# A change to a kernel

A Trainium2 kernel in Tile. Each change is traced through the code before it is run; then its result is given, and at the end why.

## The inputs

From the reference program:

~~~python
D_MODEL = 1024
BATCH = 1
SEQ = 256
DEPTH = 2
N_MIXERS = 2
Q_BLOCK = 128
ROPE_THETA = 10000.0
NORM_EPS = 1e-6
DIFF_HEAD_DIM = 64
DIFF_HEADS = D_MODEL // (2 * DIFF_HEAD_DIM)
DIFF_QK_WIDTH = DIFF_HEADS * 2 * DIFF_HEAD_DIM
DIFF_V_DIM = 2 * DIFF_HEAD_DIM
DIFF_V_WIDTH = DIFF_HEADS * DIFF_V_DIM
MLA_NOPE = 128
MLA_ROPE = 64
MLA_QK_DIM = MLA_NOPE + MLA_ROPE
MLA_V = 128
MLA_HEADS = D_MODEL // MLA_V
MLA_Q_LORA = 3 * D_MODEL // 8
MLA_KV_LORA = D_MODEL // 4
MLA_A_WIDTH = MLA_Q_LORA + MLA_KV_LORA + MLA_ROPE
N_GROUPS = 8
EXPERTS_PER_GROUP = 8
N_EXPERTS = N_GROUPS * EXPERTS_PER_GROUP
TOP_K = 2
EXPERT_FF = D_MODEL // 4
DEPTH_2 = 1
HEAD_DIM = 64
N_HEADS_SWA = D_MODEL // (2 * HEAD_DIM)
N_KV_SWA = max(1, N_HEADS_SWA // 4)
N_HEADS_FOX = D_MODEL // (2 * HEAD_DIM)
WINDOW = 128
BLOCK = 128
D_FF = ((8 * D_MODEL // 3 + 127) // 128) * 128
CONV_WIDTH = 3
EPS = 1e-6
NEG = -1e30
Q_A = N_HEADS_SWA * HEAD_DIM
KV_A = N_KV_SWA * HEAD_DIM
F_B = N_HEADS_FOX
def setup_inputs(seed=0):
    out = dict(first_inputs(seed))
    for name, value in second_inputs(seed + 1).items():
        if name != "x":
            out[name + "_2"] = value
    return out
def setup_inputs(seed=0):
    import zlib
    import numpy as np
    out = dict(_drawn_inputs(seed))
    spreads = {}
    factors = {'diff_lambda_k2': 4.106,
     'mla_q_a_norm': 5.603,
     'mla_kv_a_norm': 2.992,
     'mla_q_norm': 7.694,
     'mla_k_norm': 5.313,
     'moe_b_group': 3.882,
     'moe_b_expert': 3.93,
     'b_ada_2': 3.371,
     'g_attn_2': 7.717,
     'b_f_2': 3.42,
     'sinks_2': 170.309,
     'g_mlp_2': 4.803,
     'conv_b_2': 8.0}
    for name, (base, spread) in spreads.items():
        noise = np.random.default_rng([zlib.crc32(name.encode()), seed]).standard_normal(out[name].shape)
        drawn = base * np.exp(spread * noise) if base else spread * noise
        out[name] = __import__('jax').numpy.asarray(drawn.astype(out[name].dtype))
    for name, factor in factors.items():
        out[name] = (out[name] * factor).astype(out[name].dtype)
    return out
~~~

## The kernel

This version passes the check below. Parts that the changes do not touch are left out, as marked.

~~~python
import math
from contextlib import ExitStack
import concourse.bass as bass
import concourse.tile as tile
from concourse import mybir
from concourse.bass import ds, ts
from concourse._compat import with_exitstack
F32 = mybir.dt.float32
F32R = mybir.dt.float32r
I32 = mybir.dt.int32
AF = mybir.ActivationFunctionType
ALU = mybir.AluOpType
AX = mybir.AxisListType
ET = mybir.EngineType
PSUM = bass.MemoryType.PSUM
P = 128
T = 2
D = 1024
KD = 8
EPS = 1e-6
NEG = -1e30
BIG = 1000.0
CAP = 32
REGIONS = 16
FF2 = 2816
NFF = 22
D_IN = 2312
C_ID, C_MASK, C_ROPE, C_US, C_UI, C_IOTA, C_DIST, C_N = 0, 128, 512, 768, 896, 1024, 1064, 1448
ROWS = (("attn_norm", 16), ("ffn_norm", 16), ("g_attn_2", 8), ("g_mlp_2", 8), ("c_2", 8), ("diff_subln", 1),
        ("mla_q_a_norm", 3), ("mla_kv_a_norm", 2), ("mla_q_nope", 1), ("mla_k_nope", 1))
BCS = (("lq1", 64), ("lk1", 64), ("lq2", 64), ("lk2", 64), ("dq", 64), ("dk", 64), ("mq", 64), ("mk", 64),
       ("rb0", 72), ("rb1", 72), ("bf", 8), ("sinks", 8))
def offsets(table):
    o, n = {}, 0
    for name, k in table:
        o[name] = n
        n += k
    return o, n
VR, NROWS = offsets(ROWS)
BC, NBC = offsets(BCS)
def dram(ap, offset, dims):
    return bass.AP(tensor=ap.tensor, offset=ap.offset + offset, ap=dims)
def view(t, shape):
    v = t[:, :math.prod(shape)]
    if len(shape) == 2:
        v = v.rearrange("p (a b) -> p a b", a=shape[0])
    elif len(shape) == 3:
        v = v.rearrange("p (a b c) -> p a b c", a=shape[0], b=shape[1])
    elif len(shape) == 4:
        v = v.rearrange("p (a b c d) -> p a b c d", a=shape[0], b=shape[1], c=shape[2])
    return v
class Regions:
    def __init__(self, nc, pool, plan):
        self.nc, self.pool, self.plan = nc, pool, plan
        self.free = list(range(REGIONS))
        self.keep = 0
        self.spare, self.turn = [], 0
        self.loaded = 0
        self.tiles = {}
    def _tile(self, i, dt):
        return self.pool.tile([P, 2048], dt, tag=f"R{i}", name=f"R{i}")
    def take(self, shape, dt=F32):
        i = self.free.pop(0)
        self.keep = max(0, self.keep - 1)
        return view(self._tile(i, dt), shape), i
    def give(self, *ids):
        self.free.extend(ids)
        self.fill()
    def pieces(self, n):
        if n:
            self.spare = [self.free.pop(0) for _ in range(n)]
            self.turn = n + 1
            self.keep = max(0, self.keep - n)
        else:
            ids, self.spare = self.spare, []
            self.give(*ids)
    def pair(self):
        n = len(self.spare)
        self.turn = (self.turn + 1) % (n + 2)
        return self._tile(self.spare[self.turn], F32R) if self.turn < n else None
    def want(self, n):
        self.keep = n
        self.fill()
    def fill(self):
        while self.loaded < len(self.plan) and len(self.free) > self.keep:
            key, shape, src = self.plan[self.loaded]
            i = self.free.pop(0)
            v = view(self._tile(i, F32), shape)
            if len(src) == 1:
                self.nc.sync.dma_start(v, src[0])
            else:
                for sub, s in src:
                    self.nc.sync.dma_start(v[sub], s)
            self.tiles[key] = (v, i)
            self.loaded += 1
    def get(self, key):
        return self.tiles[key][0]
    def done(self, *keys):
        for key in keys:
            self.free.append(self.tiles.pop(key)[1])
        self.fill()
def ada_pieces(part):
    if part < 2:
        return [(("ada", part, k), k, 1, 2048 * part, 2048) for k in range(8)]
    return [(("ada", part, k), k, 2, 1024 * part, 1024) for k in range(0, 8, 2)]
def ada_plan(a, add, parts):
    for s in parts:
        for key, k, nk, c0, n in ada_pieces(s):
            add(key, (nk, n), dram(a["w_ada_2"], k * P * 6144 + c0, [[6144, P], [P * 6144, nk], [1, n]]))
            yield
    while True:
        yield
def moe_plan(a, add, i):
    E1 = 1024 * 256
    every = slice(None)
    add(("wr", i), (8, 72),
        ((every, every, slice(0, 8)), dram(a["moe_w_group"], i * D * 8, [[8, P], [1024, 8], [1, 8]])),
        ((every, every, slice(8, 72)), dram(a["moe_w_expert"], i * D * 64, [[64, P], [8192, 8], [1, 64]])))
    def down(g):
        base = (i * 64 + 4 * g) * E1
        for c in range(4):
            h, k = divmod(c, 2)
            add(("moe", i, g, "d", c), (4, 512),
                dram(a["moe_w_down"], base + k * 1024 + h * 512, [[2048, P], [E1, 4], [1, 512]]))
    for g in range(16):
        base = (i * 64 + 4 * g) * E1
        for c in range(4):
            for nm, w in (("g", a["moe_w_gate"]), ("u", a["moe_w_up"])):
                add(("moe", i, g, nm, c), (4, 512), dram(w, base + c * 512, [[2048, P], [E1, 4], [1, 512]]))
            if c == 1 and g:
                down(g - 1)
    down(15)
def make_plan(a, stop):
    plan = []
    def add(key, shape, *src):
        plan.append((key, shape, src))
    def rows(name, w, ncol, k0, nk, c0, nc_):
        add(name, (nk, nc_), dram(w, k0 * P * ncol + c0, [[ncol, P], [P * ncol, nk], [1, nc_]]))
    for hf in range(2):
        for nm, base in (("q", 0), ("k", 1024), ("v", 2048)):
            for kh in range(2):
                rows(("diff", nm, hf, kh), a["diff_w_in"], 3072, 4 * kh, 4, base + 512 * hf, 512)
    ada = ada_plan(a, add, (0,))
    for _ in range(8):
        next(ada)
    for kh in range(4):
        rows(("diff_out", kh), a["diff_w_out"], 1024, 2 * kh, 2, 0, 1024)
    moe_plan(a, add, 0)
    for j, c0, n in ((1, 384, 320), (0, 0, 384)):
        for kh in range(2):
            rows(("mla_a", j, kh), a["mla_w_a"], 704, 4 * kh, 4, c0, n)
    for i in range(2):
        rows(("kvb", i), a["mla_w_kvb"], 2048, 0, 2, 1024 * i, 1024)
        for j in range(2):
            rows(("qb", 2 * i + j), a["mla_w_qb"], 1536, 0, 3, 384 * (2 * i + j), 384)
    for kh in range(4):
        rows(("mla_out", kh), a["mla_w_out"], 1024, 2 * kh, 2, 0, 1024)
    moe_plan(a, add, 1)
    w = a["w_in_2"]
    every = slice(None)
    ada = ada_plan(a, add, (1, 4))
    for kh in range(2):
        add(("mix", "kv", kh), (4, 264),
            ((every, every, slice(0, 256)),
             dram(w, 4 * kh * P * D_IN + 512, [[D_IN, P], [P * D_IN, 4], [1, 256]])),
            ((every, every, slice(256, 264)),
             dram(w, 4 * kh * P * D_IN + 2304, [[D_IN, P], [P * D_IN, 4], [1, 8]])))
    for nm, base in (("qa", 0), ("qb", 768), ("kb", 1280), ("vb", 1792)):
        for kh in range(2):
            rows(("mix", nm, kh), w, D_IN, 4 * kh, 4, base, 512)
            next(ada)
            next(ada)
    for kh in range(4):
        rows(("mix_out", kh), a["w_out_2"], 1024, 2 * kh, 2, 0, 1024)
    ada = ada_plan(a, add, (5,))
    for _ in range(4):
        next(ada)
    for i in range(11):
        rows(("up", 0, i), a["w_up_2"], 2 * FF2, 0, 8, 256 * i, 256)
        rows(("up", 1, i), a["w_up_2"], 2 * FF2, 0, 8, FF2 + 256 * i, 256)
        rows(("down", i), a["w_down_2"], 1024, 2 * i, 2, 0, 1024)
    ends = {1: ("diff_out", 3), 2: ("moe", 0, 15, "d", 3), 3: ("mla_out", 3), 4: ("moe", 1, 15, "d", 3),
            5: ("mix_out", 3)}
    if stop in ends:
        last = [i for i, pl in enumerate(plan) if pl[0] == ends[stop]][0]
        plan = plan[:last + 1]
    return plan
def staged(n, *stages):
    for step in range(n + len(stages) - 1):
        for s in reversed(range(len(stages))):
            if stages[s] is not None and 0 <= step - s < n:
                stages[s](step - s)
@with_exitstack
def tile_model(ctx: ExitStack, tc: tile.TileContext, a: dict, out: bass.AP, stop: int = 6):
    nc = tc.nc
    V, S, G, PE = nc.vector, nc.scalar, nc.gpsimd, nc.tensor
    cp = ctx.enter_context(tc.tile_pool(name="cp", bufs=1))
    sp = ctx.enter_context(tc.tile_pool(name="sp", bufs=1))
    rp = ctx.enter_context(tc.tile_pool(name="rp", bufs=1))
    pp = ctx.enter_context(tc.tile_pool(name="pp", bufs=1, space=PSUM))
    ctx.enter_context(tc.manual_schedule(engines={ET.SP}))
    def sb(shape, tag, bufs=1, dt=F32):
        return sp.tile(shape, dt, tag=tag, name=tag, bufs=bufs)
    def t2(shape):
        return view(sp.tile([P, 512], F32, tag="t2", name="t2", bufs=5), shape)
    def t15():
        return sp.tile([P, 384], F32, tag="t15", name="t15", bufs=8)
    def t1(shape, dt=F32):
        return view(sp.tile([P, 256], dt, tag="t1", name="t1", bufs=9), shape)
    def t4(shape, dt=F32):
        return view(sp.tile([P, 1024], dt, tag="t4", name="t4", bufs=4), shape)
    def phase(*shapes):
        room, o, out = sp.tile([P, 1152], F32, tag="phase", name="phase", bufs=1), 0, []
        for shape in shapes:
            out.append(view(room[:, o:], shape))
            o += math.prod(shape)
        assert o <= 1152
        return out
    def junk(shape):
        return view(sp.tile([P, 512], F32, tag="junk", name="junk", bufs=1), shape)
    def mm_ps():
        return pp.tile([P, 512], F32, tag="mm", name="mm", bufs=3)
    def ad_ps():
        return pp.tile([P, 512], F32, tag="ad", name="ad", bufs=1)
    turn = [0]
    def acc_ps(four):
        turn[0] = (turn[0] + 1) % 4
        return ad_ps() if four and turn[0] == 0 else mm_ps()
    def token_accs():
        return [[mm_ps(), mm_ps()], [mm_ps(), ad_ps()]]
    def sc_ps():
        return pp.tile([P, 512], F32, tag="sc", name="sc", bufs=2)
    def at_ps():
        return pp.tile([P, 512], F32, tag="at", name="at", bufs=2)
    x = cp.tile([P, T, D], F32, tag="x", name="x")
    for t in range(T):
        nc.sync.dma_start(x[:, t, :], dram(a["x"], t * P * D, [[D, P], [1, D]]))
    con = cp.tile([P, C_N], F32, tag="con", name="con")
# ... lines 239 to 241 left out
    bcs = cp.tile([P, NBC], F32, tag="bcs", name="bcs")
    ffng = cp.tile([P, 2, 8], F32, tag="ffng", name="ffng")
    reg = Regions(nc, rp, make_plan(a, stop))
    reg.want(REGIONS - 3)
    nc.sync.dma_start(con[:, C_MASK:C_N], a["c_pack"][:, C_MASK:C_N])
    nc.sync.dma_start(bcs, dram(a["p_bc"], 0, [[0, P], [1, NBC]]))
    nc.sync.dma_start(ffng, a["p_ffn"])
    reg.want(9)
    ident = con[:, C_ID:C_ID + P]
    cmask = con[:, C_MASK:C_MASK + 128]
# ... lines 252 to 257 left out
    def bc(name, n):
        return bcs[:, BC[name]:BC[name] + n]
    one = cp.tile([P, 1], F32, tag="one", name="one")
    V.memset(one, 1.0)
    ones = one.to_broadcast([P, P])
    def exp_log():
        S.preload_act_table_set("natural_log_exp_and_others")
# ... lines 265 to 267 left out
    vT = cp.tile([P, NROWS], F32, tag="vT", name="vT")
    V.tensor_copy(vT, pt[:, :NROWS])
    def vcol(nm, n, off=0):
        return vT[:, VR[nm] + off:VR[nm] + off + n]
    def rsqrt(y, u):
        shp = list(y.shape)
        a1 = sp.tile(shp, F32, tag="rs_a", name="rs_a", bufs=4)
        S.activation(a1, u, AF.Ln)
        S.activation(y, a1, AF.Exp, scale=-0.5)
        a2 = sp.tile(shp, F32, tag="rs_b", name="rs_b", bufs=4)
        V.tensor_tensor(a2, y, y, op=ALU.mult)
        V.scalar_tensor_tensor(a2, a2, -0.5, u, op0=ALU.mult, op1=ALU.mult)
        V.scalar_tensor_tensor(y, a2, 1.5, y, op0=ALU.add, op1=ALU.mult)
    def row_norm():
        ss = sb([P, T], "ms_ss", 2)
        S.activation(t4((D,)), x[:, 0, :], AF.Square, accum_out=ss[:, 0:1])
        V.tensor_tensor_reduce(out=t4((D,)), in0=x[:, 1, :], in1=x[:, 1, :], scale=1.0, scalar=0.0,
                               op0=ALU.mult, op1=ALU.add, accum_out=ss[:, 1:2])
        u = sb([P, T], "ms_u", 2)
        V.tensor_scalar(u, ss, 1.0 / D, EPS, op0=ALU.mult, op1=ALU.add)
        rs = sb([P, T], "rs", 2)
        rsqrt(rs, u)
        return u, rs
    fence = []
    def behind_fence():
        order = ExitStack()
        for ins in fence:
            order.enter_context(tc.issue_after(ins))
        return order
    def row_inverse(t):
        s = sb([P, 2], "ri_s", 2)
        for hf in range(2):
            S.activation(junk((512,)), x[:, t, ts(hf, 512)], AF.Square, accum_out=s[:, hf:hf + 1])
        u = sb([P, 1], "ri_u", 2)
        V.tensor_scalar(u, s[:, 0:1], 1.0 / D, EPS, op0=ALU.mult, op1=ALU.add)
        V.scalar_tensor_tensor(u, s[:, 1:2], 1.0 / D, u, op0=ALU.mult, op1=ALU.add)
        r = sb([P, 1], "ri_r", 2)
        rsqrt(r, u)
        return r
    def split(w):
        shape = tuple(w.shape[1:])
        room = reg.pair()
        if room is None:
            hi, lo = t4(shape, F32R), t4(shape, F32R)
        else:
            hi, lo = view(room[:, 0:1024], shape), view(room[:, 1024:2048], shape)
        with behind_fence():
            S.activation(hi, w, AF.Copy)
            V.tensor_tensor(lo, w, hi.bitcast(F32), op=ALU.subtract)
        return hi, lo
    def split_to(hi, lo, src, scale=None):
        if scale is None:
            first = S.activation(hi, src, AF.Copy)
            V.tensor_tensor(lo, src, hi.bitcast(F32), op=ALU.subtract)
        else:
            first = S.activation(hi, src, AF.Copy, scale=scale)
            V.scalar_tensor_tensor(lo, src, scale, hi.bitcast(F32), op0=ALU.mult, op1=ALU.subtract)
        return first.ins
    def mm3(acc, lt, rt, start, stop, **kw):
        PE.matmul(acc, lhsT=lt[0], rhs=rt[0], start=start, stop=False, **kw)
        PE.matmul(acc, lhsT=lt[0], rhs=rt[1], start=False, stop=False, **kw)
        PE.matmul(acc, lhsT=lt[1], rhs=rt[0], start=False, stop=stop, **kw)
    cs = cp.tile([P, 8], F32, tag="cs", name="cs")
    ca = vcol("c_2", 8)
    S.activation(cs, ca, AF.Exp, scale=-1.0)
    V.tensor_scalar(cs, cs, 1.0, None, op0=ALU.add)
    V.reciprocal(cs, cs)
    V.tensor_tensor(cs, cs, ca, op=ALU.mult)
    modT = cp.tile([P, 6, 8], F32, tag="modT", name="modT")
    garow = cp.tile([P, 512], F32, tag="garow", name="garow")
    class Ada:
        def __init__(self, *parts, room=ad_ps):
            self.todo = [(s, pc) for s in parts for pc in ada_pieces(s)]
            self.room = room
        def step(self, n=1):
            for s, (key, k0, nk, _, ncol) in self.todo[:n]:
                if k0 == 0:
                    self.acc = self.room()
                w, m = reg.get(key), ncol // 4
                with behind_fence():
                    for k in range(nk):
                        for j in range(4):
                            PE.matmul(self.acc[32 * j:32 * j + 32, 0:m],
                                      lhsT=cs[:, k0 + k:k0 + k + 1].to_broadcast([P, 32]),
                                      rhs=w[:, k, m * j:m * j + m], start=(k0 + k == 0), stop=(k0 + k == 7))
                reg.done(key)
                if k0 + nk == 8:
                    self.finish(s, m)
# ... lines 356 to 378 left out
        for hf in range(2):
# ... lines 380 to 388 left out
    def transposed(src, evac):
        for kp in range(4):
            pt = sc_ps() if kp % 2 else at_ps()
            for k2 in range(2):
                for t in range(T):
                    tr = PE.transpose(pt[:, 256 * k2 + 128 * t:256 * k2 + 128 * t + 128], src(t, 2 * kp + k2), ident)
            for k2 in range(2):
                evac(2 * kp + k2, pt[:, ts(k2, 256)])
        return tr.ins
    def gained_hT(src, gain, shift=None):
        hi, r0 = reg.take((KD, 256), F32R)
        lo, r1 = reg.take((KD, 256), F32R)
        def ev(k, ps):
            if shift is None:
                split_to(hi[:, k, :], lo[:, k, :], ps, gain[:, k:k + 1])
            else:
                m = t1((256,))
                V.tensor_scalar(m, ps, gain[:, k:k + 1], shift[:, k:k + 1], op0=ALU.mult, op1=ALU.add)
                split_to(hi[:, k, :], lo[:, k, :], m)
        return (hi, lo), (r0, r1), transposed(src, ev)
# ... lines 409 to 446 left out
    def add_to_x(accs, gate=None):
        for t in range(T):
            for hf in range(2):
                xs = x[:, t, ts(hf, 512)]
                if gate is None:
                    V.tensor_tensor(xs, xs, accs[t][hf], op=ALU.add)
                else:
                    tmp = t2((512,))
                    V.tensor_tensor(tmp, accs[t][hf], gate[hf], op=ALU.mult)
                    V.tensor_tensor(xs, xs, tmp, op=ALU.add)
    def rope_tables(rt, gq, gk):
        for i, nm in enumerate((gq, gk)):
            g = bc(nm, 64)
            for t in range(T):
                G.tensor_tensor(rt[:, i, t, 0, :], ropec[:, t, 0, :], g, op=ALU.mult)
                G.tensor_tensor(rt[:, i, t, 1, 0:32], ropec[:, t, 1, 0:32], g[:, 32:64], op=ALU.mult)
                G.tensor_tensor(rt[:, i, t, 1, 32:64], ropec[:, t, 1, 32:64], g[:, 0:32], op=ALU.mult)
    def rope(dst, src, rt, i, t, n):
        ta = t2((n, 64))
        tb = t2((n, 64))
        V.tensor_tensor(ta, src, rt[:, i, t, 0:1, :].to_broadcast([P, n, 64]), op=ALU.mult)
        for hf in range(2):
            V.tensor_tensor(tb[:, :, 32 * hf:32 * hf + 32], src[:, :, 32 - 32 * hf:64 - 32 * hf],
                            rt[:, i, t, 1:2, 32 * hf:32 * hf + 32].to_broadcast([P, n, 32]), op=ALU.mult)
        G.tensor_tensor(dst, ta, tb, op=ALU.add)
    def softmax_scores(ps, dst, m0, m1, maxes):
        V.tensor_tensor_reduce(out=dst[:, 0:128], in0=ps[:, 0:128], in1=m0, scale=1.0, scalar=-3.0e38,
                               op0=ALU.add, op1=ALU.max, accum_out=maxes[0])
        V.tensor_tensor_reduce(out=dst[:, 128:384], in0=ps[:, 128:384], in1=m1, scale=1.0, scalar=-3.0e38,
                               op0=ALU.add, op1=ALU.max, accum_out=maxes[1])
    QT = ((0, slice(0, 128)), (1, slice(128, 384)))
    def probsT(pc):
        pt = at_ps()
        for b in range(3):
            PE.transpose(pt[:, ts(b, P)], pc[:, ts(b, P)], ident)
        pT = t15()
        S.activation(pT, pt[:, 0:384], AF.Copy)
        return pT
# ... lines 485 to 508 left out
    cT = cp.tile([P, 4, 44], F32, tag="cT", name="cT")
    def conv_columns():
        cw = t1((2, P))[0:88]
        G.dma_start(cw, a["p_conv"])
        pt = at_ps()
        for j in range(2):
            PE.transpose(pt[:, 88 * j:88 * j + 88], cw[:, j, :], ident[0:88, 0:88])
        S.activation(cT, pt[:, 0:176].rearrange("p (a b) -> p a b", a=4), AF.Copy)
    lam_init = 0.8 - 0.6 * math.exp(-0.3 * 0)
    def diff_attention():
# ... lines 519 to 524 left out
        V.tensor_scalar(epsp, u, EPS, None, op0=ALU.mult)
        def factors():
            lt = t1((2, 64))
            ls = sb([P, 2], "ls")
            nlam = sb([P, 1], "nlam")
            V.tensor_tensor(lt[:, 0, :], bc("lq1", 64), bc("lk1", 64), op=ALU.mult)
            V.tensor_tensor(lt[:, 1, :], bc("lq2", 64), bc("lk2", 64), op=ALU.mult)
            V.tensor_reduce(ls, lt, axis=AX.X, op=ALU.add)
            S.activation(ls, ls, AF.Exp)
            V.scalar_tensor_tensor(nlam, ls[:, 1:2], -lam_init, ls[:, 0:1], op0=ALU.add, op1=ALU.subtract)
            sub8 = sb([P, 1], "sub8")
            V.tensor_scalar(sub8, vcol("diff_subln", 1), 1.0 - lam_init, None, op0=ALU.mult)
            return nlam, sub8
        nlam, sub8 = factors()
        vreg, rv = reg.take((2, T, 512))
        held = [rv]
        oT = None
        state = {}
        for hf in range(2):
# ... lines 544 to 546 left out
            for n_, nm in enumerate("qk"):
                dst = qkreg[:, n_].rearrange("p t (g d) -> p t g d", g=8)
                sums = sb([P, T, 8], "sums" + nm, 2)
                def ev(t, ps, n_=n_, dst=dst, sums=sums):
                    pv = ps.rearrange("p (g d) -> p g d", g=8)
                    sq = t2((8, 64))
                    S.activation(sq, pv, AF.Square)
                    V.tensor_reduce(sums[:, t, :], sq, axis=AX.X, op=ALU.add)
                    rope(dst[:, t], pv, rt, n_, t, 8)
# ... lines 556 to 570 left out
            def evv(t, ps, v=v):
                S.activation(v[:, t, :], ps, AF.Copy, scale=rs[:, t:t + 1])
# ... lines 573 to 591 left out
                nm_ = sb([P, T, 2], "nm", 3)
# ... lines 593 to 632 left out
            def stage_c(hh, hf=hf):
                o, ro = state[hh]
                for t in range(T):
                    V.tensor_scalar(o[:, t, :], o[:, t, :], ro[:, t:t + 1], None, op0=ALU.mult)
                pt = at_ps()
                for t in range(T):
                    PE.transpose(pt[:, ts(t, P)], o[:, t, :], ident)
                h = 4 * hf + hh
                split_to(oT[0][:, h, :], oT[1][:, h, :], pt[:, 0:256], sub8)
# ... lines 642 to 648 left out
    def moe(i, held):
        reg.want(1)
        reg.give(*held)
        xT = [t4((4, 256)) for _ in range(2)]
        def ev(k, ps):
            dst = xT[k // 4][:, k % 4, :]
            if k % 2:
                S.activation(dst, ps, AF.Copy)
            else:
                V.tensor_copy(dst, ps)
# ... lines 659 to 664 left out
        for t in range(T):
            for k in range(KD):
                PE.matmul(plv[:, t, :], lhsT=xT[k // 4][:, k % 4, ts(t, P)], rhs=wr[:, k, :],
                          start=(k == 0), stop=(k == KD - 1))
        lg, em, sel, rk, wf = phase((T, 72), (T, 8, 8), (T, 64), (T, 64), (T, 64))
        for t in range(T):
            V.scalar_tensor_tensor(lg[:, t, :], plv[:, t, :], rs[:, t:t + 1], bc(f"rb{i}", 72),
# ... lines 672 to 680 left out
        def b8(z):
            return z.to_broadcast([P, T, 8])
        def first_max(src, tag):
            mx = sb([P, T, 1], tag + "mx")
            V.tensor_reduce(mx, src, axis=AX.X, op=ALU.max)
            eq = sb([P, T, 8], tag + "eq")
            V.tensor_tensor(eq, src, b8(mx), op=ALU.is_equal)
            V.scalar_tensor_tensor(eq, eq, -100.0, io8b, op0=ALU.mult, op1=ALU.add)
            mi = sb([P, T, 1], tag + "mi")
            V.tensor_reduce(mi, eq, axis=AX.X, op=ALU.min)
            oh = sb([P, T, 8], tag + "oh")
            V.tensor_tensor(oh, eq, b8(mi), op=ALU.is_equal)
            return mx, oh
# ... lines 694 to 701 left out
        V.scalar_tensor_tensor(e2, o1, NEG, e1, op0=ALU.mult, op1=ALU.add)
        m2, o2 = first_max(e2, "b")
        o12 = sb([P, T, 8], "o12")
        V.tensor_tensor(o12, o1, o2, op=ALU.add)
# ... lines 706 to 714 left out
        PE.matmul(pc[:, 0:64], lhsT=ones, rhs=sel[:, 1, :], start=False, stop=True)
        V.scalar_tensor_tensor(rk, sel, -BIG, pk[:, 0:128].rearrange("p (t e) -> p t e", t=2),
                               op0=ALU.mult, op1=ALU.add)
        def combine():
            ge = sb([P, T, 8], "ge")
            V.tensor_tensor(ge, gl, b8(gmx), op=ALU.subtract)
            S.activation(ge, ge, AF.Exp)
            gs = sb([P, T, 1], "gs")
            V.tensor_reduce(gs, ge, axis=AX.X, op=ALU.add)
            ed = sb([P, T, 1], "ed")
            V.tensor_tensor(ed, m2, m1, op=ALU.subtract)
            S.activation(ed, ed, AF.Exp)
            w1 = sb([P, T, 1], "w1")
            V.scalar_tensor_tensor(w1, ed, 1.0, gs, op0=ALU.add, op1=ALU.mult)
            V.reciprocal(w1, w1)
            w2 = sb([P, T, 1], "w2")
            V.tensor_tensor(w2, ed, w1, op=ALU.mult)
            ow = sb([P, T, 8], "ow")
            V.tensor_tensor(ow, o1, b8(w1), op=ALU.mult)
            ow2 = sb([P, T, 8], "ow2")
            V.tensor_tensor(ow2, o2, b8(w2), op=ALU.mult)
            V.tensor_tensor(ow, ow, ow2, op=ALU.add)
            for t in range(T):
                V.tensor_tensor(wf[:, t].rearrange("p (g e) -> p g e", g=8),
                                goh[:, t, :, None].to_broadcast([P, 8, 8]),
                                ow[:, t, None, :].to_broadcast([P, 8, 8]), op=ALU.mult)
            cmx = sb([1, 16], "cmx")
            V.tensor_reduce(cmx, pc[0:1, 0:64].rearrange("p (g e) -> p g e", g=16), axis=AX.X, op=ALU.max)
            cnt = sb([1, 16], "cnt", 1, I32)
            V.tensor_copy(cnt, cmx)
            return cnt
        sl4 = iota[:, 0:32][:, None, :].to_broadcast([P, 4, 32])
        reg.done(("wr", i))
        ovx = [t2((4, P)) for _ in range(2)]
        ovy = [sp.tile([P, 512], F32R, tag="t2", name="t2", bufs=5) for _ in range(2)]
# ... lines 750 to 752 left out
        ov4 = [t15() for _ in range(4)]
        r2 = sb([P, T, 4], "r2")
        def one_hot(rks, ov=False):
            gm = view(ov4[0], (T, 4, 32)) if ov else t1((T, 4, 32))
            for t in range(T):
                V.tensor_tensor(gm[:, t], sl4, rks[:, t, :, None].to_broadcast([P, 4, 32]), op=ALU.is_equal)
            return gm
        def gather_half(gm, xg, hb):
            pg = sc_ps()
            for k4 in range(4):
                for t in range(T):
                    PE.matmul(pg[:, ts(k4, P)], lhsT=h[:, t, 4 * hb + k4, :], rhs=gm[:, t].rearrange("p a b -> p (a b)"),
                              start=(t == 0), stop=(t == 1))
            V.tensor_tensor(xg[hb], pg.rearrange("p (k n) -> p k n", k=4),
                            gain[:, 4 * hb:4 * hb + 4, None].to_broadcast([P, 4, P]), op=ALU.mult)
        def slots():
            xg = t4((KD, P))
            return [xg[:, 0:4, :], xg[:, 4:8, :]]
        def gather(rks, ov=False):
            gm = one_hot(rks, ov)
            xg = ovx if ov else slots()
            for hb in range(2):
                gather_half(gm, xg, hb)
            return gm, xg
        def scatter_matrix(g, gm, ov=False):
            gw = view(ov4[1], (T, 4, 32)) if ov else t1((T, 4, 32))
            for t in range(T):
                V.tensor_tensor(gw[:, t], gm[:, t], wf[:, t, 4 * g:4 * g + 4, None].to_broadcast([P, 4, 32]),
                                op=ALU.mult)
            ptr = at_ps()
            for t in range(T):
                PE.transpose(ptr[:, ts(t, P)], gm[:, t].rearrange("p a b -> p (a b)"), ident)
            for t in range(T):
                PE.matmul(ptr[:, 256:257], lhsT=gw[:, t].rearrange("p a b -> p (a b)"), rhs=one,
                          start=(t == 0), stop=(t == 1))
            sc = ovs if ov else t1((256,), F32R)
            S.activation(sc, ptr[:, 0:256], AF.Copy)
            ws = ovw1 if ov else sb([P, 1], "ws", 2)
            V.tensor_copy(ws, ptr[:, 256:257])
            return sc, ws
        def gate_up_chunk(g, pgu, xg, c):
            for nm, co in (("g", 0), ("u", 256)):
                w = reg.get(("moe", i, g, nm, c))
                for kk in range(2):
                    for j in range(4):
                        gate_up_mm(pgu, xg, 2 * c + kk, j, co, w[:, j, ts(kk, 256)])
        def gate_up(g, xg, ov=False):
            pgu = ad_ps()
            for c in range(4):
                gate_up_chunk(g, pgu, xg, c)
            return hidden_T(hidden(pgu, ov), ov)
        def gate_up_mm(pgu, xg, k, j, co, w):
            PE.matmul(pgu[32 * j:32 * j + 32, co:co + 256], lhsT=xg[k // 4][:, k % 4, 32 * j:32 * j + 32], rhs=w,
                      start=(k == 0 and co == 0), stop=(k == 7), skip_group_check=True)
        def hidden(pgu, ov=False):
            hid = ov4[3][:, 0:256] if ov else t1((256,))
            S.activation(hid, pgu[:, 0:256], AF.Silu)
            hd = ov4[0][:, 0:256] if ov else t1((256,))
            V.tensor_tensor(hd, hid, pgu[:, 256:512], op=ALU.mult)
            return hd
        def hidden_T(hd, ov=False):
            pt = at_ps()
            for k in range(2):
                PE.transpose(pt[:, ts(k, P)], hd.rearrange("p (q k) -> p k q", k=2)[:, k, :], ident)
            hT2 = view(ov4[1], (2, P)) if ov else t1((2, P))
            V.tensor_copy(hT2, pt[:, 0:256].rearrange("p (k n) -> p k n", k=2))
            return hT2
        def down_mm(g, hT2):
            pys = []
            for hf in range(2):
                py = mm_ps()
                for k in range(2):
                    w = reg.get(("moe", i, g, "d", 2 * hf + k))
                    for j in range(4):
                        PE.matmul(py[32 * j:32 * j + 32, :], lhsT=hT2[:, k, 32 * j:32 * j + 32], rhs=w[:, j, :],
                                  start=(k == 0), stop=(k == 1))
                pys.append(py)
            return pys
        def weighted(pys, hf, ws, ov=False, tables=False):
            if ov:
                y = ovy
            else:
                room = t4((2, 512), F32R)
                y = [room[:, 0, :], room[:, 1, :]]
            ins = split_to(y[0], y[1], pys[hf], ws)
            if tables:
                with tc.issue_after(ins):
                    exp_log()
            return y
        def scatter(hf, sc, y):
            pos = [mm_ps() for _ in range(T)]
            for part in range(2):
                for t in range(T):
                    PE.matmul(pos[t], lhsT=sc[:, ts(t, P)], rhs=y[part], start=(part == 0), stop=(part == 1))
            for t in range(T):
                xs = x[:, t, ts(hf, 512)]
                V.tensor_tensor(xs, xs, pos[t], op=ALU.add)
        def down_more(g, hT2, sc):
            pys = down_mm(g, hT2)
            for hf in range(2):
                scatter(hf, sc[0], weighted(pys, hf, sc[1], True))
        def more_rounds(g):
            V.tensor_scalar(r2, r2, float(CAP), None, op0=ALU.subtract)
            gm, xg = gather(r2, True)
            sc = scatter_matrix(g, gm, True)
            pgu = ad_ps()
            for c in range(4):
                for w, co in ((a["moe_w_gate"], 0), (a["moe_w_up"], 256)):
                    for j in range(4):
                        G.dma_start(ovw, dram(w, (i * 64 + 4 * g + j) * 1024 * 256 + c * 512, [[2048, P], [1, 512]]))
                        for kk in range(2):
                            gate_up_mm(pgu, xg, 2 * c + kk, j, co, ovw[:, ts(kk, 256)])
            down_more(g, hidden_T(hidden(pgu, True), True), sc)
        def rounds(g, n, first):
            with tc.If(n > first * CAP):
                with tc.For_i(0, (n - first * CAP + CAP - 1) // CAP, 1):
                    more_rounds(g)
        gm, xg = one_hot(rk[:, :, 0:4]), slots()
        pgu = ad_ps()
        for c in range(4):
            if c % 2 == 0:
                gather_half(gm, xg, c // 2)
            gate_up_chunk(0, pgu, xg, c)
            reg.done(*[("moe", i, 0, nm, c) for nm in "gu"])
        cnt = combine()
        last = None
        for g in range(17):
            if g == 15:
                reg.want(8)
            if g < 16:
                n = nc.values_load(cnt[0:1, g:g + 1], min_val=0, max_val=256)
            if 0 < g < 16:
                pgu = ad_ps()
                for c in range(2):
                    gate_up_chunk(g, pgu, xg, c)
            if last is not None:
                n_, hT2, sc = last[:3]
            if 0 < g < 16:
                pys = down_mm(g - 1, hT2)
                ys = [weighted(pys, hf, sc[1]) for hf in range(2)]
            if 0 < g < 16:
                for c in range(2, 4):
                    gate_up_chunk(g, pgu, xg, c)
            if g < 16:
                hd = hidden(pgu)
            if last is not None:
                if g < 16:
                    for hf in range(2):
                        scatter(hf, sc[0], ys[hf])
                with tc.If(n_ > CAP):
                    if g > 1:
                        down_more(g - 1, *last[3])
                        rounds(g - 1, n_, 2)
                    else:
                        V.tensor_copy(r2, rk[:, :, 0:4])
                        rounds(g - 1, n_, 1)
                if g == 16:
                    pys = down_mm(15, hT2)
                    for hf in range(2):
                        scatter(hf, sc[0], weighted(pys, hf, sc[1], tables=hf == 0))
                    reg.want((7, 9)[i])
                reg.done(*[("moe", i, g - 1, "d", c) for c in range(4)])
            more = None
            if 0 < g < 16:
                with tc.If(n > CAP):
                    V.tensor_scalar(r2, rk[:, :, 4 * g:4 * g + 4], float(CAP), None, op0=ALU.subtract)
                    gm_o, xg_o = gather(r2, True)
                    sc_o = scatter_matrix(g, gm_o, True)
                    more = (gate_up(g, xg_o, True), sc_o)
                reg.done(*[("moe", i, g, nm, c) for c in range(4) for nm in "gu"])
            if g < 16:
                sc = scatter_matrix(g, gm)
                if g < 15:
                    gm, xg = one_hot(rk[:, :, 4 * g + 4:4 * g + 8]), slots()
                    gather_half(gm, xg, 0)
                hT2 = hidden_T(hd)
                if g < 15:
                    gather_half(gm, xg, 1)
                last = (n, hT2, sc, more)
        reg.give(rh)
    def mla():
        reg.pieces(2)
        hT, hr, _ = gained_hT(lambda t, k: x[:, t, ts(k, P)], vcol("attn_norm", 8, 8))
        aa, raa = reg.take((T, 704))
        aT0, ra0 = reg.take((KD, 256), F32R)
        aT1, ra1 = reg.take((KD, 256), F32R)
        aT = (aT0, aT1)
        sa = sb([P, T, 3], "sa")
        ga = vcol("mla_q_a_norm", 5)
        def columns(j, c0, n, width):
            def ev(t, ps):
                S.activation(junk((n,)), ps[:, 0:n], AF.Square, accum_out=sa[:, t, j:j + 1])
                V.tensor_copy(aa[:, t, c0:c0 + width], ps)
            gemm_tok(hT, [(("mla_a", j, kh), 4) for kh in range(2)], width, ev)
        def normed(j, c0, n):
            ua = sb([P, T], "ua", 2)
            V.scalar_tensor_tensor(ua, sa[:, :, j], 1.0 / n, epsp, op0=ALU.mult, op1=ALU.add)
            ra = sb([P, T], "ra", 2)
            rsqrt(ra, ua)
            S.activation(aa[:, 0, c0:c0 + n], aa[:, 0, c0:c0 + n], AF.Copy, scale=ra[:, 0:1])
            V.tensor_scalar(aa[:, 1, c0:c0 + n], aa[:, 1, c0:c0 + n], ra[:, 1:2], None, op0=ALU.mult)
            for k in range(c0 // P, (c0 + n) // P):
                pt = at_ps()
                for t in range(T):
                    PE.transpose(pt[:, ts(t, P)], aa[:, t, ts(k, P)], ident)
                split_to(aT0[:, k, :], aT1[:, k, :], pt[:, 0:256], ga[:, k:k + 1])
        columns(1, 384, 256, 320)
        u, rs = row_norm()
        epsp = sb([P, T], "epsp")
        V.tensor_scalar(epsp, u, EPS, None, op0=ALU.mult)
        rt, kpe, pq = phase((2, T, 2, 64), (T, 64), (512,))
        rope_tables(rt, "mq", "mk")
        normed(1, 384, 256)
        columns(0, 0, 384, 384)
        reg.want(6)
        reg.give(*hr)
        normed(0, 0, 384)
        for t in range(T):
# ... lines 971 to 977 left out
        held = []
        oT = None
        state = {}
        for i in range(2):
# ... lines 982 to 991 left out
            for c in range(2):
                ws = split(w[:, :, ts(c, 512)])
                for t in range(T):
# ... lines 995 to 1002 left out
                    S.activation(vv[:, t, hh:hh + 2, :], pv[:, :, 1, :], AF.Copy)
            reg.done(("kvb", i))
            uk = sb([P, T, 4], "uk", 2)
            V.tensor_tensor(uk, ks, sa[:, :, 2:3].to_broadcast([P, T, 4]), op=ALU.add)
# ... lines 1007 to 1014 left out
            for j2 in range(2):
# ... lines 1016 to 1023 left out
                for t in range(T):
# ... lines 1025 to 1029 left out
                    rope(qp[:, t, 2 * j2:2 * j2 + 2, :], pv[:, :, 128:192], rt, 0, t, 2)
                reg.done(("qb", 2 * i + j2))
            uq = sb([P, T, 4], "uq", 2)
            V.tensor_scalar(uq, qss, 1.0 / 192, EPS, op0=ALU.mult, op1=ALU.add)
# ... lines 1034 to 1045 left out
            def stage_a(h, qp=qp, kp=kp, qn=qn, kn=kn, qs=qs, nqs=nqs):
# ... lines 1047 to 1060 left out
                V.tensor_scalar(kT, pt[:, 256:512], gqk[:, 0:1], None, op0=ALU.mult)
                ps = sc_ps()
                rsl = slice(64 * (h % 2), 64 * (h % 2) + 64)
                PE.matmul(ps[:, 0:128], lhsT=qT[:, 0:128], rhs=kT[:, 0:128], start=True, stop=False)
# ... lines 1065 to 1068 left out
            def stage_b(h, vv=vv, i=i):
                pT = probsT(state[h])
                po = at_ps()
                PE.matmul(po[:, 0:256], lhsT=vv[:, 0, h, :], rhs=pT[:, 0:256], start=True, stop=False,
                          skip_group_check=True)
                PE.matmul(po[:, 128:256], lhsT=vv[:, 1, h, :], rhs=pT[:, 256:384], start=False, stop=True,
                          skip_group_check=True)
                split_to(oT[0][:, 4 * i + h, :], oT[1][:, 4 * i + h, :], po[:, 0:256])
# ... lines 1077 to 1096 left out
    def mixer():
# ... lines 1098 to 1105 left out
        def evkv(t, ps):
            for r in range(2):
                V.tensor_copy(kd[:, t, :, :].rearrange("p (v r) d -> p v r d", r=2)[:, :, r, :],
                              ps[:, 0:128].rearrange("p (v d) -> p v d", v=2))
            S.activation(va[:, t].rearrange("p a b -> p (a b)"), ps[:, 128:256], AF.Copy)
            V.tensor_tensor(fl[:, t, :], ps[:, 256:264], bc("bf", 8), op=ALU.add)
        gemm_tok(hT, [(("mix", "kv", kh), 4) for kh in range(2)], 264, evkv)
        def ev_to(dst):
            def f(t, ps):
                (S.activation(dst[:, t, :], ps, AF.Copy) if t else V.tensor_copy(dst[:, t, :], ps))
            return f
# ... lines 1117 to 1122 left out
        V.tensor_scalar(ab, ab, 1.0, None, op0=ALU.add)
        S.activation(ab, ab, AF.Ln)
        V.scalar_tensor_tensor(fl, fl, 0.0, ab, op0=ALU.min, op1=ALU.subtract)
        pf = at_ps()
        PE.matmul(pf[:, 0:8], lhsT=uincl, rhs=fl[:, 0, :], start=True, stop=True)
# ... lines 1128 to 1139 left out
        def pair_T(src):
            pt = at_ps()
            for t in range(T):
                PE.transpose(pt[:, ts(t, P)], src(t), ident)
            dst = t1((256,))
            V.tensor_copy(dst, pt[:, 0:256])
            return dst
        def av(po, c, v0, v1, pT):
            rs_ = slice(64 * c, 64 * c + 64)
            PE.matmul(po[rs_, 0:256], lhsT=v0, rhs=pT[:, 0:256], start=True, stop=False, skip_group_check=True)
            PE.matmul(po[rs_, 128:256], lhsT=v1, rhs=pT[:, 256:384], start=False, stop=True, skip_group_check=True)
        def swa_a(h):
# ... lines 1152 to 1158 left out
            rsl = slice(64 * c, 64 * c + 64)
            ps = sc_ps()
            PE.matmul(ps[:, 0:128], lhsT=qT[rsl, 0:128], rhs=kT[rsl, 0:128], start=True, stop=True)
            PE.matmul(ps[:, 128:384], lhsT=qT[rsl, 128:256], rhs=kT[rsl, 0:256], start=True, stop=True)
# ... lines 1163 to 1166 left out
        def swa_b(h):
            hp, c = divmod(h, 2)
            if c == 0:
                state["po"] = at_ps()
            pT = probsT(state[h])
            av(state["po"], c, va[:, 0, hp // 2, :], va[:, 1, hp // 2, :], pT)
            if c == 1:
                split_to(oT[0][:, hp, :], oT[1][:, hp, :], state["po"][:, 0:256])
# ... lines 1175 to 1188 left out
        def fox_b(h):
            hp, c = divmod(h, 2)
            if c == 0:
                state["po"] = at_ps()
            pT = probsT(state[h])
            av(state["po"], c, vb[:, 0, ts(h, 64)], vb[:, 1, ts(h, 64)], pT)
            if c == 1:
                split_to(oT[0][:, 4 + hp, :], oT[1][:, 4 + hp, :], state["po"][:, 0:256])
        staged(8, swa_a, None, swa_b)
        for nm, dst in (("qb", qb), ("kb", kb), ("vb", vb)):
# ... lines 1199 to 1205 left out
    def mlp(held):
# ... lines 1207 to 1213 left out
        def up(j):
# ... lines 1215 to 1238 left out
            state[j] = hs
        def down(j):
            i, j2 = divmod(j, 2)
            if j == NFF - 2:
                state["gate"] = gate_row(5)
            hs = state.pop(j)
            ws = split(reg.get(("down", i))[:, j2, :])
            for t in range(T):
                for hf in range(2):
                    mm3(accs[t][hf], [z[:, ts(t, P)] for z in hs], [z[:, ts(hf, 512)] for z in ws],
                        j == 0, j == NFF - 1)
            if j2 == 1:
                reg.done(("up", 0, i), ("up", 1, i), ("down", i))
# ... lines 1252 to 1269 left out
    held = diff_attention()
# ... lines 1271 to 1273 left out
        held = mla()
# ... lines 1275 to 1277 left out
        held = mixer()
# ... lines 1279 to 1283 left out
_WEIGHTS = ['x', 'diff_w_in', 'diff_w_out', 'mla_w_a', 'mla_w_qb', 'mla_w_kvb', 'mla_w_out', 'moe_w_group',
# ... lines 1285 to 1327 left out
def kernel(**inputs):
# ... lines 1329 to 1335 left out
    for name, a in _arrays(inputs).items():
        arrays[f"in_{name}_dram"] = a
        args[name] = nc.dram_tensor(f"in_{name}_dram", a.shape, _mybir.dt.from_np(a.dtype),
                                    kind="ExternalInput").ap()
    out = nc.dram_tensor("out_0_dram", (1, 256, 1024), _mybir.dt.float32, kind="ExternalOutput").ap()
# ... lines 1341 to 1345 left out
~~~

## The check

Each version is built for the chip and then run in the instruction-level simulator with its race detector on. The run must end, and the outputs must be finite and agree with the reference within bounds. A version can fail by a data race, a semaphore race, a deadlock, NaN or inf, wrong values, a read of memory that it has not written, or a refusal by the build. The simulator fills memory that was never written with NaN and refuses most reads of bytes that still belong to an earlier tile. Tile gives a tile its slot at its first write; tiles of one tag take their slots in the order in which the code first writes them, while other ready work may be reordered; a deadlock over slots is found when the kernel is built.

## Change 1, to the kernel above

~~~diff
--- before.py
+++ after.py
@@ -124,10 +124,12 @@
                 dram(a["moe_w_down"], base + k * 1024 + h * 512, [[2048, P], [E1, 4], [1, 512]]))
     for g in range(16):
         base = (i * 64 + 4 * g) * E1
+        if g == 15:
+            down(14)
         for c in range(4):
             for nm, w in (("g", a["moe_w_gate"]), ("u", a["moe_w_up"])):
                 add(("moe", i, g, nm, c), (4, 512), dram(w, base + c * 512, [[2048, P], [E1, 4], [1, 512]]))
-            if c == 1 and g:
+            if c == 1 and 0 < g < 15:
                 down(g - 1)
     down(15)
 def make_plan(a, stop):
@@ -867,6 +869,18 @@
             with tc.If(n > first * CAP):
                 with tc.For_i(0, (n - first * CAP + CAP - 1) // CAP, 1):
                     more_rounds(g)
+        def further(g):
+            V.tensor_scalar(r2, rk[:, :, 4 * g:4 * g + 4], float(CAP), None, op0=ALU.subtract)
+            gm_o, xg_o = gather(r2, True)
+            return xg_o, scatter_matrix(g, gm_o, True)
+        def beyond(g, n, more):
+            with tc.If(n > CAP):
+                if g:
+                    down_more(g, *more)
+                    rounds(g, n, 2)
+                else:
+                    V.tensor_copy(r2, rk[:, :, 0:4])
+                    rounds(0, n, 1)
         gm, xg = one_hot(rk[:, :, 0:4]), slots()
         pgu = ad_ps()
         for c in range(4):
@@ -876,59 +890,70 @@
             reg.done(*[("moe", i, 0, nm, c) for nm in "gu"])
         cnt = combine()
         last = None
-        for g in range(17):
-            if g == 15:
-                reg.want(8)
-            if g < 16:
-                n = nc.values_load(cnt[0:1, g:g + 1], min_val=0, max_val=256)
-            if 0 < g < 16:
+        for g in range(15):
+            n = nc.values_load(cnt[0:1, g:g + 1], min_val=0, max_val=256)
+            if g:
                 pgu = ad_ps()
                 for c in range(2):
                     gate_up_chunk(g, pgu, xg, c)
-            if last is not None:
-                n_, hT2, sc = last[:3]
-            if 0 < g < 16:
+                n_, hT2, sc, more = last
                 pys = down_mm(g - 1, hT2)
                 ys = [weighted(pys, hf, sc[1]) for hf in range(2)]
-            if 0 < g < 16:
                 for c in range(2, 4):
                     gate_up_chunk(g, pgu, xg, c)
-            if g < 16:
-                hd = hidden(pgu)
-            if last is not None:
-                if g < 16:
-                    for hf in range(2):
-                        scatter(hf, sc[0], ys[hf])
-                with tc.If(n_ > CAP):
-                    if g > 1:
-                        down_more(g - 1, *last[3])
-                        rounds(g - 1, n_, 2)
-                    else:
-                        V.tensor_copy(r2, rk[:, :, 0:4])
-                        rounds(g - 1, n_, 1)
-                if g == 16:
-                    pys = down_mm(15, hT2)
-                    for hf in range(2):
-                        scatter(hf, sc[0], weighted(pys, hf, sc[1], tables=hf == 0))
-                    reg.want((7, 9)[i])
+            hd = hidden(pgu)
+            if g:
+                for hf in range(2):
+                    scatter(hf, sc[0], ys[hf])
+                beyond(g - 1, n_, more)
                 reg.done(*[("moe", i, g - 1, "d", c) for c in range(4)])
             more = None
-            if 0 < g < 16:
+            if g:
                 with tc.If(n > CAP):
-                    V.tensor_scalar(r2, rk[:, :, 4 * g:4 * g + 4], float(CAP), None, op0=ALU.subtract)
-                    gm_o, xg_o = gather(r2, True)
-                    sc_o = scatter_matrix(g, gm_o, True)
-                    more = (gate_up(g, xg_o, True), sc_o)
+                    xg_o, sc_o = further(g)
+                    pgu = ad_ps()
+                    for c in range(4):
+                        gate_up_chunk(g, pgu, xg_o, c)
+                    more = (hidden_T(hidden(pgu, True), True), sc_o)
                 reg.done(*[("moe", i, g, nm, c) for c in range(4) for nm in "gu"])
-            if g < 16:
-                sc = scatter_matrix(g, gm)
-                if g < 15:
-                    gm, xg = one_hot(rk[:, :, 4 * g + 4:4 * g + 8]), slots()
-                    gather_half(gm, xg, 0)
-                hT2 = hidden_T(hd)
-                if g < 15:
-                    gather_half(gm, xg, 1)
-                last = (n, hT2, sc, more)
+            sc = scatter_matrix(g, gm)
+            gm, xg = one_hot(rk[:, :, 4 * g + 4:4 * g + 8]), slots()
+            gather_half(gm, xg, 0)
+            hT2 = hidden_T(hd)
+            gather_half(gm, xg, 1)
+            last = (n, hT2, sc, more)
+        reg.want(8)
+        with tc.manual_schedule(engines={ET.PE}):
+            n = nc.values_load(cnt[0:1, 15:16], min_val=0, max_val=256)
+            n_, hT2, sc, more = last
+            pys = down_mm(14, hT2)
+            for hf in range(2):
+                scatter(hf, sc[0], weighted(pys, hf, sc[1]))
+            beyond(14, n_, more)
+            reg.done(*[("moe", i, 14, "d", c) for c in range(4)])
+            pgu, pgu_o = ad_ps(), mm_ps()
+            for c in range(2):
+                gate_up_chunk(15, pgu, xg, c)
+            with tc.If(n > CAP):
+                xg_o, sc_o = further(15)
+                for c in range(2):
+                    gate_up_chunk(15, pgu_o, xg_o, c)
+            for c in range(2, 4):
+                gate_up_chunk(15, pgu, xg, c)
+            hd = hidden(pgu)
+            sc = scatter_matrix(15, gm)
+            hT2 = hidden_T(hd)
+            with tc.If(n > CAP):
+                for c in range(2, 4):
+                    gate_up_chunk(15, pgu_o, xg_o, c)
+                more = (hidden_T(hidden(pgu_o, True), True), sc_o)
+            reg.done(*[("moe", i, 15, nm, c) for c in range(4) for nm in "gu"])
+            beyond(15, n, more)
+            pys = down_mm(15, hT2)
+            for hf in range(2):
+                scatter(hf, sc[0], weighted(pys, hf, sc[1], tables=hf == 0))
+        reg.want((7, 9)[i])
+        reg.done(*[("moe", i, 15, "d", c) for c in range(4)])
         reg.give(rh)
     def mla():
         reg.pieces(2)
~~~

### Trace

**Step 1. Hunks in order.**
- `moe_plan`: for `g == 15`, `down(14)` moves ahead of the eight gate/up loads. This alters only the load order into regions R0..R15.
- New helpers `further(g)` (r2, ovx, ov4, ovs, ovw1, tags sc and at) and `beyond(g, n, more)` (down_more and rounds under an If).
- The loop becomes `range(15)`. `gate_up` is inlined in the If with `pgu = ad_ps()`.
- Group 15 is peeled under `tc.manual_schedule(engines={ET.PE})`. `down(14)` and its scatter come first. The further tokens' gate/up accumulates in `pgu_o = mm_ps()`, split over two Ifs, the first while `pgu` is open in tag ad.
- `want(8)`, `want((7, 9)[i])` and the done calls are re-placed.

**Step 2. Does every `reg.get` find its key when the code is traced?** `moe` calls `want(1)`. The take of the region that becomes `rh` lies in left-out lines; `reg.give(rh)` shows one is held, leaving 15 for weights.
- After `wr` is done: gu0 (8), gu1 c0-1 (4), d0 (3).
- Group 0 gives 8 back: d0's last, gu1 c2-3 (4), gu2 c0-1 (3).
- At g=1, live are d0 4, gu1 8, gu2 3. Done d0 loads gu2's last c0-1 piece and three of d1. Done gu1 loads d1's last, gu2 c2-3 and three of gu3. The pattern 4+8+3 repeats.
- Entering g=14: d13 4, gu14 8, and the next three in the new plan are d14 c0..c2. Done d13 (4) loads d14 c3 and three of gu15. Done gu14 (8) loads five of gu15 and three of d15. Live: d14 4, gu15 8, d15 3, free 0.

`want(8)` then loads nothing. `down_mm(14, hT2)` finds all of d14, and done d14 leaves 4 free, which is not above 8. All gu15 reads, both normal and further, precede `reg.done(*[("moe", i, 15, nm, c) ...])`. That call makes 12 free, so four loads go out while `len(self.free) > self.keep`: d15 c3 and three of the next phase. `beyond(15, n, more)` and `down_mm(15, hT2)` come after it, so d15 is complete. Free is 8, as the old code left it before its `want((7, 9)[i])`. No missing key.

**Step 3. Can the SP loads wait on something behind them?** d15 c3 goes to the first region freed by d14. Its last readers are `down_mm(14, ...)` and the `down_more(14, ...)` in `beyond(14, ...)`, both earlier in the code than any reader of d15. gu15 sits in regions of d13 and gu14, released within g=13..14. No load depends on work behind its own readers, so no cycle appears.

**Step 4. Is tag ad (one slot) safe?** In the loop, `hd = hidden(pgu)` reads the normal accumulator before the If rebinds `pgu = ad_ps()`. The rebound tile is read by `hidden(pgu, True)` in the same If, and the next trip makes a new tile. In the peeled part, `beyond(14, n_, more)` may run `more_rounds`, which takes an ad tile, but it stands before the first matmul into the new `pgu`. While `pgu` is open (chunks 0-1, If, chunks 2-3), the If contains only `further` (sc, at) and `pgu_o` (mm). Next, `hd = hidden(pgu)` frees it, and only then can `beyond(15, ...)` take ad. Had the further tokens kept ad, that would have been a deadlock; `pgu_o = mm_ps()` avoids it.

**Step 5. Is tag mm (three slots) safe?** `down_mm(14)` takes two. `scatter(0)` takes the third, and its second tile reuses pys[0], evacuated by `split_to` beforehand. `scatter(1)` follows in the same way, since pys[1] is read by `weighted` first. `beyond(14)` repeats it. `pgu_o` is first written in the If after these and last read by `hidden(pgu_o, True)` in the second If. No mm tile is first written between those two places: `scatter_matrix` and `hidden_T` use at, and `gather_half` uses sc. So `beyond(15)` again has three slots.

**Step 6. Do the accumulation bits hold across the interruption?** `start=(k == 0 and co == 0)` clears one bank in quadrant j. The gate columns' k=0 matmul clears, and the up columns 256:512 find clear bits and overwrite. The Trainium skill's PSUM page says a clear covers the output's 2 KiB bank and the written quadrants only. `pgu` and `pgu_o` are live in different banks, so alternating chunks cannot clear each other's bits. k runs 0..3 then 4..7 in both, with `stop` at 7. Manual order on the PE keeps this sequence.

**Step 7. Do the overflow buffers survive between the two Ifs?** `further(15)` writes r2, gm in ov4[0], gw in ov4[1], ovx, ovs, ovw1. Between the Ifs run normal chunks, `hidden(pgu)` (t1), `scatter_matrix(15, gm)` (t1, ws) and `hidden_T(hd)` (t1): none uses `ov=True`. The second If reads ovx, then writes ov4[3], ov4[0], ov4[1]; gm and gw were consumed in the first If. `beyond(15)` reads ov4[1], ovs, ovw1 through `more`. Both Ifs test the same `n`, so `pgu_o` and ovx are read only where written. The old code also carried ov4[1] from one If to a later one.

**Step 8. Are r2 and the round counts right?** `further(14)` sets r2 = rank − 32, and `rounds(14, n_, 2)` subtracts further before `further(15)` resets r2. With n=70: first round normal, second by `down_more`, then ceil((70−64)/32)=1 loop round. Group 0 still copies rank and starts at 1. Values agree with the old ones.

**Step 9. Are names and early reads bound?** `last` from g=14 gives n_, hT2, sc, more. `gm, xg` for group 15 are made at the end of g=14 from `rk[:, :, 60:64]`, in range. `gm_o` in `further` is local and leaves `gm` intact. At g=1 `more` is None, but `beyond(0, ...)` does not unpack it. `sc` of 14 is last used before it is rebound.

**Step 10. Does fixed PE order create a wait cycle?** PE order: down 14, scatters, optional beyond, chunks 0-1, If, chunks 2-3, transposes, If, beyond, down 15, scatters. Each PE input from ScalarE or VectorE, except the constant `one`, derives from earlier PE results. Tag t4 (four) holds xg plus `weighted` rooms. Tag t1 (nine) holds gm, sc, hT2, hd and short-lived tiles, each freed by earlier-listed work. `exp_log` under `issue_after(ins)` follows a ScalarE copy, with no backward edge. How a nested manual_schedule combines with the outer SP one is not printed; region slots are still released by data dependence.

**Step 11. Are operands legal?** Every new matmul repeats existing shapes: 32 output partitions at 32j, 256 columns, fp32. `hidden` reads PSUM with ScalarE and VectorE, one PSUM input each.

**Step 12. Weighing.** No fault follows from the printed lines. The riskiest new access is `pgu_o`, accumulated over two Ifs, the first while `pgu` is open; distinct live banks and `hidden(pgu_o, True)` before `beyond(15, n, more)` close it. The remaining doubt is a build-time cycle from manual PE order around the Ifs. The forecast is that the version will pass.

Verdict before the run: it passes the check (chance of passing: 80 in 100).

### Result

The version passed the check.

## Why change 1 passed

A near version deadlocked:

~~~text
DeadlockException: Deadlock detected!
Tile phase_10246 (needed by I-10247, InstTensorTensor from kernel.py::461) is waiting for a slot of tag 'phase' (without tag= or offset=, a tile's tag is its name) of pool 'sp' (bufs=1); all of that tag's slots are held by phase_1581.
Tile sc_9478 (needed by I-9403, BassTileConditionalBlock from kernel.py::875) is waiting for a slot of tag 'sc' (without tag= or offset=, a tile's tag is its name) of pool 'pp' (bufs=2); only 1 of that tag's slots is held (by sc_9330), but this control-flow block can't start until as many are free as its body uses.
[cut]
~~~

From that version to this one:

~~~diff
--- before.py
+++ after.py
@@ -125,8 +125,10 @@
     for g in range(16):
         base = (i * 64 + 4 * g) * E1
+        if g == 15:
+            down(14)
         for c in range(4):
             for nm, w in (("g", a["moe_w_gate"]), ("u", a["moe_w_up"])):
                 add(("moe", i, g, nm, c), (4, 512), dram(w, base + c * 512, [[2048, P], [E1, 4], [1, 512]]))
-            if c == 1 and g:
+            if c == 1 and 0 < g < 15:
                 down(g - 1)
     down(15)
@@ -924,7 +926,4 @@
         with tc.manual_schedule(engines={ET.PE}):
             n = nc.values_load(cnt[0:1, 15:16], min_val=0, max_val=256)
-            pgu = sc_ps()
-            for c in range(2):
-                gate_up_chunk(15, pgu, xg, c)
             n_, hT2, sc, more = last
             pys = down_mm(14, hT2)
@@ -933,5 +932,7 @@
             beyond(14, n_, more)
             reg.done(*[("moe", i, 14, "d", c) for c in range(4)])
-            pgu_o = ad_ps()
+            pgu, pgu_o = ad_ps(), mm_ps()
+            for c in range(2):
+                gate_up_chunk(15, pgu, xg, c)
             with tc.If(n > CAP):
                 xg_o, sc_o = further(15)
~~~

The weakest place is the block `beyond(14, n_, more)`: it may not be entered while an accumulator that is read only later holds a slot its body needs. Its body reaches `more_rounds`, where `gather` takes `sc_ps()` twice and `pgu = ad_ps()` takes the single ad slot.

The near version made `pgu = sc_ps()` and ran chunks 0-1 before `beyond(14, n_, more)`. That tile is released by `hidden(pgu)`, after chunks 2-3, and manual PE order puts those after the block. The message states the rule: the control-flow block "can't start until as many are free as its body uses", with one of two sc slots held by `sc_9330`. The tile is likely this `pgu`. Counting back from the diff's line numbers puts the blocked line at `with tc.If(n > CAP)` in `beyond`. The `phase` wait is likely a consequence.

Here `pgu, pgu_o = ad_ps(), mm_ps()` and the first `gate_up_chunk(15, pgu, xg, c)` stand after that block. The only block inside the lifetime of `pgu` before `hidden(pgu)` uses sc, at and one mm slot, and no tile that is read only after the block holds any of them when it starts; the mm slot then stays with `pgu_o` until `hidden(pgu_o, True)` in the second block. `beyond(15, n, more)` follows the reads of both accumulators.

On a chip. No chip run of this version is shown, and a pass in the simulator leaves that open.

The trace in hindsight. Step 4 decided it: the block "stands before the first matmul into the new `pgu`". Step 5 does the same for mm. The recount agrees: 4+8+3 regions per trip, d14 4, gu15 8 and d15 3 before the tail, four loads after the last gu15 release, and one loop round for n=70. Step 4 argued from single slots and did not use the message's rule that a block needs all its body's slots before it starts; its order satisfies that rule too. Step 2 rests partly on the left-out take of `rh`. The pass settles step 10's doubt about the nested `manual_schedule` and a build-time cycle, for this kernel only.

When a tile that the block's body does not use is kept open around a `tc.If` under a manual engine order, count the slots of its tag that the whole block's body uses, callees included, and check that the open tile is read before the block or leaves as many slots free as the body uses.
